# A change to a kernel

A Trainium2 kernel in raw Bass. Each change is traced through the code before it is run; then its result is given, and at the end why.

## The inputs

From the reference program:

~~~python
D_MODEL = 1024
BATCH = 1
SEQ = 512
DEPTH = 2
D_MIX = D_MODEL
W_CONV = D_MIX // 4
W_GLA = D_MIX // 4
W_MLA = D_MIX // 4
W_CFM = D_MIX // 4
SC_WIDTH = 3
GLA_HEADS = 4
GLA_DV = W_GLA // GLA_HEADS
GLA_DK = GLA_DV // 2
GLA_LOWRANK = 16
GLA_TAU = 16.0
GLA_CHUNK = 64
MLA_HEADS = 4
MLA_V_DIM = W_MLA // MLA_HEADS
MLA_NOPE = 64
MLA_ROPE = 32
MLA_Q_RANK = 256
MLA_KV_RANK = 128
ROPE_BASE = 10000.0
Q_BLOCK = 128
CFM_WIDTH = 31
D_FF = 2816
FFN_CONV_WIDTH = 3
DN_ALPHA = (2.0 * DEPTH) ** 0.25
DN_BETA = (8.0 * DEPTH) ** -0.25
EPS = 1e-5
SPLIT_SIZES = (
    W_CONV, W_CONV, W_CONV,
    GLA_HEADS * GLA_DK, GLA_HEADS * GLA_DK, W_GLA, W_GLA,
    GLA_LOWRANK, GLA_LOWRANK,
    MLA_Q_RANK, MLA_KV_RANK, MLA_ROPE,
    2 * W_CFM,
)
D_IN = sum(SPLIT_SIZES)
CHUNK = 64
N_MEM = 256
ROPE_THETA = 10000.0
LN_EPS = 1e-5
POOL_GROUPS = 4
POOL_GROUP_DIM = 128
POOL_WINDOWS = (2, 4, 8, 16)
POOL_WIDTH = POOL_GROUPS * POOL_GROUP_DIM
ATT_HEADS = 8
ATT_HEAD_DIM = 64
def setup_inputs(seed=0):
    out = dict(first_inputs(seed))
    for name, value in second_inputs(seed + 1).items():
        if name != "x":
            out[name + "_2"] = value
    return out
def setup_inputs(seed=0):
    import zlib
    import numpy as np
    out = dict(_drawn_inputs(seed))
    spreads = {}
    factors = {'b_gla_a': 5.862,
     'g_gla_head': 10.802,
     'g_mla_q': 5.06,
     'g_cfm_ln': 16.157,
     'b_cfm_ln': 11.242,
     'b_in_2': 6.198,
     'pool_scale_2': 8.989}
    for name, (base, spread) in spreads.items():
        noise = np.random.default_rng([zlib.crc32(name.encode()), seed]).standard_normal(out[name].shape)
        drawn = base * np.exp(spread * noise) if base else spread * noise
        out[name] = __import__('jax').numpy.asarray(drawn.astype(out[name].dtype))
    for name, factor in factors.items():
        out[name] = (out[name] * factor).astype(out[name].dtype)
    return out
~~~

## The kernel

This version passes the check below. Parts that the changes do not touch are left out, as marked.

~~~python
from contextlib import ExitStack
import concourse.bass as bass
from concourse import mybir
P = 128
S = 512
NT = S // P
D = 1024
KC = D // P
L = 2
F32 = mybir.dt.float32
F32R = mybir.dt.float32r
I32 = mybir.dt.int32
# ... lines 13 to 16 left out
ADD, SUB, MUL, MAX, MIN = ALU.add, ALU.subtract, ALU.mult, ALU.max, ALU.min
# ... lines 18 to 22 left out
D_FF = 2816
FC = D_FF // P
# ... lines 25 to 27 left out
MH, NOPE, ROPE, MD = 4, 64, 32, 96
R0 = NOPE
MLA_SCALE = MD ** -0.5
NE, NG = 16, 4
# ... lines 32 to 37 stand in the diff
N_KONST = K_TURN + 4 * P
N_ANGLES = 96
# ... lines 40 to 57 left out
    for k, (first, half) in enumerate(((0, 16), (16, 16), (32, 32), (64, 32))):
# ... lines 59 to 216 left out
    def __init__(self, name, sem, step=1):
        self.name, self.sem, self.step = name, sem, step
        self.counts = COUNTS.get(name, (0, 0, 0))
        self.paced = sum(TURNS[n].get(name, 0) for n in PACED)
        self.first = (0, self.counts[0], self.counts[0] + L * self.counts[1])
    def at(self, lane, k):
        layer_is = self.counts[lane.block]
        if lane.block == 2 and self.paced:
            layer_is -= self.paced * TURN_MAX
            k = lane.past * self.paced + k
        return lane.layer * (layer_is * self.step) + (self.first[lane.block] + k) * self.step
    def up(self, lane):
        lane.raised[self] = lane.raised.get(self, 0) + 1
        return self.step
    def last(self, lane, back=0):
        k = lane.raised[self] - back
        if lane.turn is not None:
            k = lane.turn[1] * TURNS.get(lane.turn[0], {}).get(self.name, 0) + k
        return self.at(lane, k)
class Lane:
    def __init__(self, eng, began):
        self.eng, self.began = eng, began
        self.enter(0, 0)
    def enter(self, block, layer):
        self.block, self.layer, self.raised, self.turn = block, layer, {}, None
# ... lines 242 to 246 left out
        self.turn, self.begun = (name, reg), dict(self.raised)
    def loop_end(self, count):
        name, _ = self.turn
# ... lines 250 to 254 left out
        self.turn = None
# ... lines 256 to 258 left out
    def alone(self, value):
        value = self.eng.to_reg(value) if self.block else value
        self.eng.wait_ge(self.began, 1)
        return value
class Stream:
    PER = (0, 96, 92)
    def __init__(self, sb, sem):
        self.raw = [sb(f"unit_raw{i}", [P, 1024], F32) for i in range(RAW)]
        self.hi = [sb(f"unit_hi{i}", [P, 1024], F32R) for i in range(SPLIT)]
        self.lo = [sb(f"unit_lo{i}", [P, 1024], F32R) for i in range(SPLIT)]
        self.loaded = [sem(f"unit_loaded{i}") for i in range(RAW)]
        self.hi_made = sem("unit_hi_made")
# ... lines 271 to 276 stand in the diff
        if pool is not None:
# ... lines 278 to 284 stand in the diff
        sp.eng.wait_ge(self.split, sp.alone(self.number(sp, j, turn, size) + 1))
        for dst, src in parts:
            sp.eng.dma_start(dst, src).then_inc(self.loaded[j % RAW], 16)
# ... lines 288 to 309 stand in the diff
        return self.hi[j % SPLIT], self.lo[j % SPLIT]
    def hi_is(self, pe, j, turn=0, size=RAW):
        return self.number(pe, j, turn, size) + 1
# ... lines 313 to 319 stand in the diff
             for w, e in ((0, s), (2, s - 1), (1, s)) if 0 <= e < NE
             for k in range(4)]
    AT = {unit: n for n, unit in enumerate(UNITS)}
    def __init__(self, sem, raw, hi, lo):
        self.raw, self.hi, self.lo = raw, hi, lo
        self.loaded = [sem(f"feed_loaded{i}") for i in range(self.RAW // 2)]
        self.hi_made, self.split, self.done = sem("feed_hi_made"), sem("feed_split"), sem("feed_done")
    def number(self, lane, n):
        return lane.layer * len(self.UNITS) + n
    def prime(self, pool, pe):
        if pool is not None:
            for _ in range(self.RAW):
                pool.nop().then_inc(self.split, 1)
        if pe is not None:
            for _ in range(self.SPLIT):
                pe.nop().then_inc(self.done, 1)
    def load(self, sp, n, src):
# ... lines 337 to 339 left out
        sp.eng.wait_ge(self.split, sp.alone(self.number(sp, n) + 1))
        sp.eng.dma_start(dst, src).then_inc(self.loaded[n % self.RAW // 2], 16)
    def high(self, act, n):
        laps = act.layer * (len(self.UNITS) // self.RAW) + n // self.RAW + 1
        act.eng.wait_ge(self.loaded[n % self.RAW // 2], laps * 32)
        act.eng.wait_ge(self.done, self.number(act, n) + 1)
        act.eng.activation(self.hi[n % self.SPLIT], self.raw[n % self.RAW], ACT.Copy).then_inc(self.hi_made, 1)
    def low(self, dve, n):
        dve.eng.wait_ge(self.hi_made, self.number(dve, n) + 1)
        dve.eng.tensor_tensor(self.lo[n % self.SPLIT], self.raw[n % self.RAW],
                              self.hi[n % self.SPLIT].bitcast(F32), SUB).then_inc(self.split, 1)
    def hi_is(self, lane, n):
        return self.number(lane, n) + 1
    def split_is(self, lane, n):
        return self.number(lane, n) + 1 + self.RAW
# ... lines 355 to 357 left out
    pe.matmul(out, wh, xh, start=first, stop=False)
    pe.matmul(out, wh, xl, start=False, stop=False)
def triple(pe, out, wh, wl, xh, xl, first, last):
    pe.matmul(out, wh, xh, start=first, stop=False)
    pe.matmul(out, wh, xl, start=False, stop=False)
    return pe.matmul(out, wl, xh, start=False, stop=last)
def flat(ap):
    return ap.rearrange("p a b -> p (a b)")
def over(ap, shape):
    return ap.broadcast_to(shape)
def build(nc, t, out):
    ctx = ExitStack()
    with ctx:
        def sb(name, shape, dt=F32, to=ctx):
            return to.enter_context(nc.sbuf_tensor(name, shape, dt))
        def sem(name):
            return ctx.enter_context(nc.semaphore(name))
# ... lines 375 to 378 left out
        xT_hi = sb("xT_hi", [P, KC, S], F32R)
        xT_lo = sb("xT_lo", [P, KC, S], F32R)
        ring = Stream(sb, sem)
        konst = sb("konst", [P, K_END])
        gb = sb("gb", [P, 2, D])
# ... lines 384 to 391 left out
        mv = sb("mv", [P, NT, 2])
        sd = sb("sd", [P, NT])
        rs = sb("rs", [P, NT])
        pcol = sb("pcol", [P, 224])
        gaup = sb("gaup", [32, 2, P])
        eps, unit1 = small[:, 0:1], small[:, 1:2]
        ident = konst[:, K_ID:K_ID + P]
        bank = [ctx.enter_context(nc.psum_tensor(f"bank{i}", [P, S], F32)) for i in range(8)]
# ... lines 400 to 405 stand in the diff
        scp = s1("scp", [P, 2, S + 2])
# ... lines 407 to 414 left out
        over_c = ExitStack()
        pm = [sb(f"pm{i}", [P, S], F32, over_c) for i in range(2)]
        pT = [sb(f"pT{i}", [P, NT, P], F32, over_c) for i in range(2)]
        og2 = sb("og2", [P, NT, W], F32, over_c)
        over_c.close()
        c_hi, c_lo = s1("c_hi", [P, 3, S], F32R), s1("c_lo", [P, 3, S], F32R)
# ... lines 421 to 432 stand in the diff
        qh = gb[:, :, :].rearrange("p a (b n) -> p (a b) n", n=S)
        kdT = proj[:, 6:8, :].rearrange("p a (c n) -> p (a c) n", n=P)
        ya = [proj[:, 1, :], proj[:, 4, :]]
        spare = flat(glu[:])[:, 0:NT * W]
        ffn = ExitStack()
        s4 = lambda name, shape, dt=F32: sb(name, shape, dt, ffn)
        g_hi, g_lo = s4("g_hi", [P, FC, S], F32R), s4("g_lo", [P, FC, S], F32R)
# ... lines 440 to 442 left out
        v_step, a_step = signal("v_step"), signal("a_step")
        set_up = signal("set_up")
        tab_arg, tab_sin, tab_mm, tab_ev = signal("tab_arg"), signal("tab_sin"), signal("tab_mm"), signal("tab_ev")
        gb_ld = signal("gb_ld", 16)
        norm_var, norm_sd, norm_z = signal("norm_var"), signal("norm_sd"), signal("norm_z")
# ... lines 448 to 467 left out
        up_ev, up_cv, up_act, up_val, up_hi, up_lo = (signal(n) for n in (
# ... lines 469 to 471 left out
        block = ctx.enter_context(nc.Block())
        def norm_v(V, n, last_unit, summed=None):
            def sums(i):
                if summed:
                    summed(i)
                if last_unit is None:
                    return
                if i < NT - 1:
                    V.eng.wait_ge(tile_sum.sem, tile_sum.at(V, (NT - 1) * n + i + 1))
                else:
                    V.eng.wait_ge(ring.done, ring.products(V, last_unit))
                for x in range(2):
                    c = slice(x * S, x * S + S)
                    V.eng.scalar_tensor_tensor(h[:, i, c], h[:, i, c], ALPHA, bank[2 * i + x][:], MUL, ADD).then_inc(v_step.sem, v_step.up(V))
            def moments(i):
                for x in range(2):
                    V.eng.bn_stats(stats[:, i, x, :], h[:, i, x * S:x * S + S]).then_inc(v_step.sem, v_step.up(V))
            def variance(i):
                V.eng.wait_ge(v_step.sem, V.alone(v_step.last(V)))
                V.eng.bn_aggr(mv[:, i, :], flat(stats[:, i, :, :])).then_inc(norm_var.sem, norm_var.up(V))
            def low(i):
                for x in range(2):
                    V.eng.wait_ge(norm_hi.sem, norm_hi.at(V, 2 * (NT * n + i) + x + 1))
# ... lines 495 to 509 stand in the diff
                if i + 1 < NT:
                    V.eng.wait_ge(v_step.sem, v_step.last(V, 1))
                    moments(i + 1)
# ... lines 513 to 515 left out
                V.eng.scalar_tensor_tensor(h[:, i, :], h[:, i, :], rs[:, i:i + 1], gb[:, 1, :], MUL, ADD).then_inc(norm_z.sem, norm_z.up(V))
# ... lines 517 to 520 left out
            low(NT - 1)
        def norm_a(A, n):
            def deviation(i):
                A.eng.wait_ge(norm_var.sem, norm_var.at(A, NT * n + i + 1))
                A.eng.activation(sd[:, i:i + 1], mv[:, i, 1:2], ACT.Sqrt, bias=eps).then_inc(norm_sd.sem, norm_sd.up(A))
            def high(i):
                for x in range(2):
# ... lines 528 to 538 stand in the diff
                T.eng.wait_ge(norm_z.sem, norm_z.at(T, NT * n + i + 1))
                for x in range(2):
# ... lines 541 to 544 left out
        def load_gb(A, g_row, b_row):
            A.eng.dma_start(gb[:, 0, :], over(g_row, [P, D])).then_inc(gb_ld.sem, gb_ld.up(A))
            A.eng.dma_start(gb[:, 1, :], over(b_row, [P, D])).then_inc(gb_ld.sem, gb_ld.up(A))
        def row(name, layer):
            return t[name][bass.ds(layer, 1), :]
        def chunk(T, units, j, out_bank, cols=slice(0, P), turn=0, size=RAW, kc=KC, n=S, src=None):
            wh, wl = (w[j % SPLIT][:, 0:kc * P].rearrange("p (k c) -> p k c", c=P) for w in (units.hi, units.lo))
            xh, xl = src or ([xT_hi[:, k, :] for k in range(kc)], [xT_lo[:, k, :] for k in range(kc)])
            T.eng.wait_ge(units.hi_made, units.hi_is(T, j, turn, size))
            for k in range(kc):
                two_of_three(T.eng, out_bank[:, 0:n], wh[:, k, :], xh[k], xl[k], k == 0)
            T.eng.wait_ge(units.split, units.split_is(T, j, turn, size))
            for k in range(kc):
                last = T.eng.matmul(out_bank[:, 0:n], wl[:, k, :], xh[k], start=False, stop=k == kc - 1)
            last.then_inc(units.done, 1)
# ... lines 560 to 564 left out
        U_UQ, U_UKV, U_GV, U_OUT, U_UP, U_DOWN = 6, 8, 10, 22, 30, 74
        U_OF = [0, 1, 2, 3, 4, 5, 7, 9] + list(range(14, 22))
        CHUNK_BANK = [k % 2 for k in range(6)] + [0, 1] + [(k + 1) % 2 for k in range(8, 14)] + [0, 0]
        WIDTH1 = {U_UQ: 768, U_UKV: 512}
        GV_BANK = (0, 5, 6, 7)
        HEAD_BANK = (2, 3, 6, 7)
        OUT_ORDER = (2, 3, 4, 5, 6, 7, 0, 1)
# ... lines 572 to 574 left out
        BEGUN = [("gv", j, 4) for j in range(4)] + [("chunk", k, 6) for k in range(8, 14)] + [("mean", 0, 1), ("chunk", 14, 6), ("var", 0, 1), ("chunk", 15, 6)]
        TAPS0 = 8
# ... lines 577 to 582 stand in the diff
            return ring.raw[j % RAW][:, :].rearrange("p (k c) -> p k c", c=P)
        def loads1(E):
# ... lines 585 to 588 left out
            for j in range(U_OUT):
# ... lines 590 to 608 left out
            with E.eng.Fori(0, FC // 2) as i:
                for s in range(4):
                    dst, j = cols3(U_UP + s), i * 2 + s // 2 + FC * (s % 2)
                    ring.load(E, U_UP + s, [(dst[:, x:x + 4, :], up[:, x:x + 4, bass.ds(j * P, P)]) for x in (0, 4)], turn=i)
            rows_unit(E, U_DOWN, FC, t["w_ffn_down"], l)
        def rows_unit(E, first, count, w, l, order=None):
            w = w[bass.ds(l, 1)].rearrange("o (k p) n -> (o p) k n", p=P)
            for k in range(count):
                dst = ring.raw[(first + k) % RAW]
                row = order[k] if order else k
# ... lines 619 to 625 stand in the diff
            with G.eng.Fori(0, FC // 2) as i:
                for s in range(4):
                    ring.low(G, U_UP + SPLIT + s, turn=i)
            for j in range(U_DOWN + SPLIT, U_DOWN + FC):
                ring.low(G, j)
# ... lines 631 to 640 stand in the diff
                    if hi:
                        T.eng.matmul(o, x_hi[:, row, c], wh[:, n], start=k == 0, stop=False)
                        T.eng.matmul(o, x_lo[:, row, c], wh[:, n], start=False, stop=False)
                    if lo:
                        last = T.eng.matmul(o, x_hi[:, row, c], wl[:, n], start=False, stop=k == count - 1)
                return last if lo else None
            if late:
                for k in range(SPLIT):
                    ready(k)
                    T.eng.wait_ge(ring.split, ring.split_is(T, first + k))
                    for i in range(2, NT):
                        passes(k, i, True, True)
                late()
                for k in range(SPLIT):
# ... lines 655 to 661 stand in the diff
                    ready(k)
                T.eng.wait_ge(ring.hi_made, ring.hi_is(T, first + k))
                for i in range(NT):
                    passes(k, i, True, False)
                T.eng.wait_ge(ring.split, ring.split_is(T, first + k))
# ... lines 667 to 690 stand in the diff
                last = T.eng.matmul(bank[b][:], mean_of[:], sq[:, i, :], start=i == 0, stop=i == n - 1)
            last.then_inc(rms_mm.sem, rms_mm.up(T))
# ... lines 693 to 698 left out
        def tensor1(T):
            pe = T.eng
            T.eng.wait_ge(norm_lo.sem, norm_lo.at(T, 0))
            def projected(k):
                o, j = bank[CHUNK_BANK[k]][:], U_OF[k]
                wh, wl = (w[j % SPLIT][:].rearrange("p (k c) -> p k c", c=P) for w in (ring.hi, ring.lo))
# ... lines 705 to 712 left out
                T.eng.wait_ge(ring.hi_made, ring.hi_is(T, j))
# ... lines 714 to 717 left out
                T.eng.wait_ge(ring.split, ring.split_is(T, j))
# ... lines 719 to 724 left out
            def values(j):
                wh, wl = ring.weights(T, U_GV + j)
# ... lines 727 to 802 left out
            wh, wl = ring.weights(T, U_UQ)
            wh, wl = (w[:, 0:768].rearrange("p (k n) -> p k n", k=2) for w in (wh, wl))
# ... lines 805 to 822 left out
            wh, wl = ring.weights(T, U_UKV)
# ... lines 824 to 827 left out
            wh, wl = (w[:, 0:S].rearrange("p (h n) -> p h n", h=MH)[:, :, NOPE:P] for w in (wh, wl))
# ... lines 829 to 877 left out
            def rows_ready(k):
                s, count = ((tok_lo, 2), (tok_lo, 4), (y_lo, 2), (y_lo, 4))[k // 2]
                T.eng.wait_ge(s.sem, s.at(T, count))
                if k == 0:
                    T.eng.wait_ge(m_or.sem, m_or.at(T, 4))
                    T.eng.wait_ge(g_oev.sem, g_oev.at(T, 8))
# ... lines 884 to 890 stand in the diff
                for s in range(4):
                    if s == 2:
# ... lines 893 to 899 stand in the diff
            for i, src in enumerate(srcs):
                A.eng.activation(sq[:, i, :], src, ACT.Square).then_inc(rms_sq.sem, rms_sq.up(A))
        def rstd_a(A, r, b, scale=1.0):
# ... lines 903 to 908 left out
        def gain_a(A, first, dst, src):
            for i in range(2):
                A.eng.wait_ge(y_val.sem, y_val.at(A, first + i + 1))
                A.eng.activation(xT_hi[:, dst + i, :], src[i], ACT.Copy, scale=col(G_BR + dst + i)).then_inc(y_hi.sem, y_hi.up(A))
# ... lines 913 to 915 left out
        def tok_hi_a(A, n, dst):
            for x in range(2):
                A.eng.wait_ge(tok_tr.sem, tok_tr.at(A, 2 * n + x + 1))
                A.eng.activation(xT_hi[:, dst + x, :], bank[2 + x][:], ACT.Copy, scale=col(G_BR + dst + x)).then_inc(tok_hi.sem, tok_hi.up(A))
        def scalar1(A):
# ... lines 921 to 1007 left out
            for n in range(17):
                if n:
# ... lines 1010 to 1012 left out
                    act.activation(flat(pT[(n - 1) % 2][:]), bank[B_TR][:], ACT.Copy).then_inc(at_te.sem, at_te.up(A))
# ... lines 1014 to 1020 left out
                for what, k, _ in BEGUN[ended:begun_by(pieces)]:
                    if what == "chunk":
                        evicted(k)
                    elif what == "gv":
                        unit_done(U_GV + k)
                        if k == 3:
                            for i in range(NT):
                                act.activation(gvgg[:, i, 0:W], bank[GV_BANK[i]][:, 0:W], ACT.Copy).then_inc(gv_ev.sem, gv_ev.up(A))
# ... lines 1029 to 1031 left out
            rstd_a(A, 2, 1)
            for what, k, _ in BEGUN[ended:]:
                if what == "chunk":
                    evicted(k)
            load_gb(A, t["ln1_g"][bass.ds(l, 1), :], t["ln1_b"][bass.ds(l, 1), :])
            for i in range(2):
                A.eng.wait_ge(cfm_ln.sem, cfm_ln.at(A, i + 1))
                act.activation(u[:, i, :], u[:, i, :], ACT.Silu, bias=col(B_CF + i)).then_inc(a_step.sem, a_step.up(A))
            A.eng.wait_ge(a_step.sem, a_step.last(A))
            squares_a(A, [u[:, i, :] for i in range(2)])
# ... lines 1042 to 1047 left out
            squares_a(A, ya)
            rstd_a(A, 4, 0)
# ... lines 1050 to 1055 stand in the diff
            with act.Fori(0, FC // 2) as i:
                A.loop("a_up", i)
                for s in range(4):
                    q, x = s // 2, s % 2
                    ring.high(A, U_UP + SPLIT + s, turn=i)
                    act.activation(cv[x][:], bank[s][:], ACT.Copy, scale=tap_of(i, s, 1)).then_inc(up_ev.sem, up_ev.up(A))
                    if x:
# ... lines 1063 to 1065 left out
                        act.activation(g_hi[:, bass.ds(i * 2 + q, 1), :], bank[2 * q][:].unsqueeze(1), ACT.Copy).then_inc(up_hi.sem, up_hi.up(A))
# ... lines 1067 to 1070 left out
        def tap_of(i, s, tap):
            first = W_UP + 22 * (s % 2) + s // 2 + tap * 44
            return flat(pcol[:, first:].rearrange("p (n a) -> p n a", a=1)[:, bass.ds(i * 2, 1), :])
        def gain_v(V, first, dst, src):
            for i in range(2):
                V.eng.wait_ge(y_hi.sem, y_hi.at(V, first + i + 1))
                V.eng.scalar_tensor_tensor(xT_lo[:, dst + i, :], src[i], col(G_BR + dst + i),
                                                  xT_hi[:, dst + i, :].bitcast(F32), MUL, SUB).then_inc(y_lo.sem, y_lo.up(V))
        def tok_ms_v(V, w, src):
            V.eng.tensor_tensor(spare, flat(src[:]), flat(src[:]), MUL).then_inc(v_step.sem, v_step.up(V))
# ... lines 1081 to 1083 left out
        def tok_y_v(V, k, src):
            V.eng.wait_ge(tok_sd.sem, tok_sd.at(V, k))
            V.eng.reciprocal(gst[:, 32:36], gst[:, 16:20]).then_inc(v_step.sem, v_step.up(V))
# ... lines 1087 to 1094 left out
        def vector1(V):
# ... lines 1096 to 1143 left out
            turn = u[R0:MD, 1, :]
# ... lines 1145 to 1313 left out
        U2_IW, U2_V, U2_MK, U2_PW, U2_MV, U2_G, U2_OUT, U2_R = 5, 14, 26, 30, 31, 35, 83, 91
# ... lines 1315 to 1327 left out
        b_hi, b_lo = s5("b_hi", [P, 12, S], F32R), s5("b_lo", [P, 4, S], F32R)
# ... lines 1329 to 1331 left out
        d_lo = s5("d_lo", [P, 4, S], F32R)
        ranked = s5("ranked", [P, 4 * S])
        up = s5("up", [P, 4, S])
# ... lines 1335 to 1337 left out
        bm_lo = s5("bm_lo", [P, 4, S], F32R)
# ... lines 1339 to 1351 left out
        late = ExitStack()
# ... lines 1353 to 1401 left out
        gt_sig, gt_use, mg_hi, mg_lo, rt_sc, rt_oh, rt_rank, rt_dest, be_ok, rt_tr, slot_oh, slot_mm = (signal(n) for n in (
            "gt_sig", "gt_use", "mg_hi", "mg_lo", "rt_sc", "rt_oh", "rt_rank", "rt_dest", "be_ok", "rt_tr", "slot_oh", "slot_mm"))
        x_tr, x_hi, x_lo, act_h, h_val, h_tr, h_hi, h_lo, y_ev, yg_use = (signal(n) for n in (
            "x_tr", "x_hi", "x_lo", "act_h", "h_val", "h_tr", "h_hi", "h_lo", "y_ev", "yg_use"))
        ov_begin, ov_products, ov_read, ov_val = (signal(n) for n in ("ov_begin", "ov_products", "ov_read", "ov_val"))
        ov_wt, ov_x, ov_st = (signal(n, 16) for n in ("ov_wt", "ov_x", "ov_st"))
        h_st, rb_ld = (signal(n, 16) for n in ("h_st", "rb_ld"))
# ... lines 1409 to 1414 stand in the diff
            def wide(j, c):
                dst = cols3(j)
                ring.load(E, j, [(dst[:, x:x + 4, :], w[:, x:x + 4, c:c + P]) for x in (0, 4)])
            def pairs(j0, src, c0):
                for j in range(4):
                    dst = ring.raw[(j0 + j) % RAW][:, :].rearrange("p (k n) -> p k n", k=2)
# ... lines 1421 to 1464 left out
            E.eng.wait_ge(be_ok.sem, E.alone(be_ok.at(E, 1)))
# ... lines 1466 to 1468 left out
            with sp.Fori(0, NOV) as bb:
                E.loop("sp_moe", bb)
                with E.eng.If(bb < E.turns):
                    e = sp.value_load(bei[0:1, bass.ds(bb, 1)], min_val=0, max_val=NE - 1)
                    le = sp.snap(l * NE + e)
                    E.eng.wait_ge(feed.split, E.alone(feed.split_is(E, len(Feed.UNITS) - 1)))
                    E.eng.wait_ge(ov_begin.sem, E.alone(ov_begin.at(E, bb * 2)))
# ... lines 1476 to 1484 left out
        def splits2(G):
            g = G.eng
            widths = {U2_IW: 64, U2_PW: S}
            for j in range(U2_G):
                ring.part(G, j, width=widths.get(j, 1024))
# ... lines 1490 to 1496 stand in the diff
            G.eng.wait_ge(y_zero.sem, G.alone(y_zero.at(G, 0)))
            def gather(e):
                if e >= 2:
                    G.eng.wait_ge(x_tr.sem, G.alone(x_tr.at(G, 2 * (e - 1))))
                if e:
                    G.eng.wait_ge(xb_ld.sem, G.alone(xb_ld.at(G, e)))
# ... lines 1503 to 1505 left out
            def store(e):
                G.eng.wait_ge(y_ev.sem, G.alone(y_ev.at(G, 2 * e + 2)))
                if e:
                    G.eng.wait_ge(y_st.sem, G.alone(y_st.at(G, e)))
# ... lines 1510 to 1518 left out
            G.eng.wait_ge(y_st.sem, G.alone(y_st.at(G, NE)))
            G.eng.wait_ge(be_ok.sem, G.alone(be_ok.at(G, 1)))
# ... lines 1521 to 1547 left out
        def tensor2(T):
# ... lines 1549 to 1579 left out
            for c in range(ROPED):
# ... lines 1581 to 1585 left out
                if c == 4:
                    wh, wl = (w[:, 0:64].rearrange("p (k c) -> p k c", k=KC) for w in ring.weights(T, U2_IW))
# ... lines 1588 to 1602 left out
            for j in range(4):
                wh, wl = ring.weights(T, U2_V + j)
# ... lines 1605 to 1624 left out
            wh, wl = (w[:, 0:S].rearrange("p (g e) -> p g e", g=4) for w in ring.weights(T, U2_PW))
# ... lines 1626 to 1630 left out
            for j in range(4):
                wh, wl = ring.weights(T, U2_MV + j)
# ... lines 1633 to 1651 left out
            def passes(j, kc, ah, al, o):
                wh, wl = (w[j % SPLIT][:, 0:kc * P].rearrange("p (k c) -> p k c", c=P) for w in (ring.hi, ring.lo))
                T.eng.wait_ge(ring.hi_made, ring.hi_is(T, j))
                for k in range(kc):
                    two_of_three(pe, o, wh[:, k, :], ah[k], al[k], k == 0)
                    if k % 2:
                        yield
                T.eng.wait_ge(ring.split, ring.split_is(T, j))
                for k in range(kc):
                    last = pe.matmul(o, wl[:, k, :], ah[k], start=False, stop=k == kc - 1)
                    if k == kc - 1:
                        last.then_inc(ring.done, 1)
                    if k % 4 == 3:
                        yield
# ... lines 1666 to 1710 left out
            for s in range(NT * AH + 5):
# ... lines 1712 to 1735 left out
                if s >= 5 and (s - 5) % AH == AH - 1:
                    i = (s - 5) // AH
                    T.eng.wait_ge(a_or.sem, a_or.at(T, i + 1))
                    for c in range(4):
                        last = pe.transpose(bank[6 + i % 2][:, c * P:c * P + P], otok[:, c * P:c * P + P], ident)
# ... lines 1741 to 1747 stand in the diff
            for k in range(KC):
                last = triple(pe, bank[0][0:NE, :], wh[:, k, :], wl[:, k, :], xT_hi[:, k, :], xT_lo[:, k, :], k == 0, k == 7)
            last.then_inc(ring.done, 1)
            T.eng.wait_ge(rt_sc.sem, T.alone(rt_sc.at(T, 1)))
# ... lines 1752 to 1756 left out
            pe.matmul(bank[1][:, NT * NE:2 * NT * NE], ones[:], flat(oh[:, 2, :, :]), start=True, stop=True).then_inc(rt_rank.sem, rt_rank.up(T))
# ... lines 1758 to 1775 left out
            def up_unit(w, e, k):
                n = Feed.AT[w, e, k]
                wh, wl = (b[n % Feed.SPLIT].rearrange("p (k n) -> p k n", k=2) for b in (feed.hi, feed.lo))
# ... lines 1779 to 1787 left out
            def down_unit(e, k):
                n = Feed.AT[2, e, k]
                wh, wl = feed.hi[n % Feed.SPLIT], feed.lo[n % Feed.SPLIT]
# ... lines 1791 to 1826 left out
            with pe.Fori(0, NOV) as bb:
                T.loop("t_moe", bb)
                with T.eng.If(bb < T.turns):
                    T.eng.wait_ge(ov_x.sem, ov_x.at(T, bb + 1))
                    _, last = rows_turned(xb[0])
# ... lines 1832 to 1854 left out
        def scalar2(A):
# ... lines 1856 to 1936 left out
            for i in range(NT):
                pieces += M_PIECES[18 + i]
                A.eng.wait_ge(tok_tr.sem, tok_tr.at(A, i + 1))
                act.activation(b_hi[:, 8:12, i * P:i * P + P], bank[6 + i % 2][:].rearrange("p (c n) -> p c n", c=4), ACT.Copy).then_inc(tok_hi.sem, tok_hi.up(A))
                sigmoids(sigmoids_by(pieces))
            for s in range(NT * AH + 3):
# ... lines 1943 to 1949 left out
                if 0 < s <= NT * AH:
# ... lines 1951 to 1955 left out
                    act.activation(flat(apT[k % 2])[:, 0:nk], bank[4 + k % 2][:, 0:nk], ACT.Copy).then_inc(at_te.sem, at_te.up(A))
                if s >= 3 and (s - 3) % AH == AH - 1:
                    i = (s - 3) // AH
                    A.eng.wait_ge(a_ot.sem, a_ot.at(A, i + 1))
# ... lines 1960 to 1968 stand in the diff
            act.dma_start(row128[:], t["konst"][:, K_END:K_END + P]).then_inc(rb_ld.sem, rb_ld.up(A))
            A.eng.wait_ge(ring.done, ring.products(A, U2_R))
            act.activation(scT[:], bank[0][0:NE, :], ACT.Sigmoid).then_inc(rt_sc.sem, rt_sc.up(A))
            def x_high(e):
                for y in range(2):
                    A.eng.wait_ge(x_tr.sem, x_tr.at(A, 2 * e + y + 1))
                    act.activation(xbT_hi[e % 2][:, 4 * y:4 * y + 4, :], bank[y][:].rearrange("p (k t) -> p k t", k=4), ACT.Copy).then_inc(x_hi.sem, x_hi.up(A))
            def hidden_high(e):
                A.eng.wait_ge(h_tr.sem, h_tr.at(A, e + 1))
                act.activation(flat(hT_hi[:]), bank[4][:], ACT.Copy).then_inc(h_hi.sem, h_hi.up(A))
# ... lines 1979 to 1981 left out
            for n in range(Feed.SPLIT, len(Feed.UNITS) + Feed.SPLIT):
# ... lines 1983 to 1987 left out
                if (w, k) == (0, 3):
                    A.eng.wait_ge(feed.done, feed.products(A, n - Feed.SPLIT))
# ... lines 1990 to 2016 left out
        def vector2(V):
# ... lines 2018 to 2239 left out
            number = konst[:, K_BNO:K_BNO + NE]
# ... lines 2241 to 2437 left out
        def _(sp):
# ... lines 2439 to 2442 left out
        def _(pool):
            program(Lane(pool, began), "gpsimd")
        @block.tensor
        def _(pe):
            program(Lane(pe, began), "tensor")
        @block.scalar
        def _(act):
            program(Lane(act, began), "scalar")
        @block.vector
        def _(dve):
# ... lines 2453 to 2474 left out
~~~

## The check

Each version is built for the chip and then run in the instruction-level simulator with its race detector on. The run must end, and the outputs must be finite and agree with the reference within bounds. A version can fail by a data race, a semaphore race, a deadlock, NaN or inf, wrong values, a read of memory that it has not written, or a refusal by the build. The simulator fills memory that was never written with NaN and refuses most reads of bytes that still belong to an earlier tile.

## Change 1, to the kernel above

~~~diff
--- before.py
+++ after.py
@@ -32,6 +32,7 @@
 NOV = 2 * S // P
 NB = NOV + NE
 RAW, SPLIT = 4, 2
+HELD = 6
 K_ID, K_SWA, K_SWB, K_TRF, K_TRB, K_HEAD, K_BLK, K_FREQ, K_CNT, K_REV, K_TOK, K_BNO, K_END = (
     0, 128, 256, 384, 512, 640, 644, 900, 904, 968, 984, 1000, 1026)
 K_TURN = K_END + P
@@ -271,6 +272,24 @@
         self.split = sem("unit_split")
         self.done = sem("unit_done")
         self.base = (0, 0, L * self.PER[1])
+        self.homes, self.early = {}, {}
+    def hold(self, block, first, after, buffers):
+        count = len(buffers) // 2
+        for q in range(count):
+            self.homes[block, first + q] = buffers[2 * q], buffers[2 * q + 1]
+            self.early[block, first + q] = first + q - SPLIT - after[q]
+        if first + count < self.PER[block]:
+            following = [(block, first + count), (block, first + count + 1)]
+        else:
+            following = [(1, 0), (1, 1), (2, 0), (2, 1)]
+        for unit in following:
+            self.early[unit] = count
+    def pair(self, block, j, turn=0):
+        slot = self.hi[j % SPLIT], self.lo[j % SPLIT]
+        return self.homes.get((block, j), slot) if isinstance(turn, int) and turn == 0 else slot
+    def free(self, lane, j, turn=0, size=RAW):
+        early = self.early.get((lane.block, j), 0) if isinstance(turn, int) and turn == 0 else 0
+        return self.number(lane, j, turn, size) + 1 + HELD - early
     def number(self, lane, j, turn=0, size=RAW):
         return lane.layer * self.PER[lane.block] + turn * size + (self.base[lane.block] + j)
     def prime(self, pool, pe):
@@ -278,7 +297,7 @@
             for _ in range(RAW):
                 pool.nop().then_inc(self.split, 1)
         if pe is not None:
-            for _ in range(SPLIT):
+            for _ in range(SPLIT + HELD):
                 pe.nop().then_inc(self.done, 1)
     def load(self, sp, j, parts, turn=0, size=RAW):
         assert len(parts) == 2
@@ -288,22 +307,22 @@
     def part(self, pool, j, turn=0, size=RAW, width=1024):
         n = self.number(pool, j, turn, size)
         laps = pool.layer * (self.PER[pool.block] // RAW) + turn * (size // RAW) + (self.base[pool.block] + j) // RAW
-        raw, hi, lo = self.raw[j % RAW][:, 0:width], self.hi[j % SPLIT][:, 0:width], self.lo[j % SPLIT][:, 0:width]
+        raw, hi, lo = (b[:, 0:width] for b in (self.raw[j % RAW], *self.pair(pool.block, j, turn)))
         pool.eng.wait_ge(self.loaded[j % RAW], laps * 32 + 32)
-        pool.eng.wait_ge(self.done, pool.alone(n + 1))
+        pool.eng.wait_ge(self.done, pool.alone(self.free(pool, j, turn, size)))
         pool.eng.tensor_scalar(hi, raw, 1.0, 0.0, MUL, ADD).then_inc(self.hi_made, 1)
         pool.eng.wait_ge(self.hi_made, n + 1)
         pool.eng.tensor_tensor(lo, raw, hi.bitcast(F32), SUB).then_inc(self.split, 1)
     def high(self, act, j, turn=0, size=RAW, width=1024):
-        n = self.number(act, j, turn, size)
+        hi, _ = self.pair(act.block, j, turn)
         laps = act.layer * (self.PER[act.block] // RAW) + turn * (size // RAW) + (self.base[act.block] + j) // RAW
         act.eng.wait_ge(self.loaded[j % RAW], laps * 32 + 32)
-        act.eng.wait_ge(self.done, n + 1)
-        act.eng.activation(self.hi[j % SPLIT][:, 0:width], self.raw[j % RAW][:, 0:width], ACT.Copy).then_inc(self.hi_made, 1)
+        act.eng.wait_ge(self.done, self.free(act, j, turn, size))
+        act.eng.activation(hi[:, 0:width], self.raw[j % RAW][:, 0:width], ACT.Copy).then_inc(self.hi_made, 1)
     def low(self, pool, j, turn=0, size=RAW, width=1024):
         n = self.number(pool, j, turn, size)
         pool.eng.wait_ge(self.hi_made, n + 1)
-        raw, hi, lo = (b[:, 0:width] for b in (self.raw[j % RAW], self.hi[j % SPLIT], self.lo[j % SPLIT]))
+        raw, hi, lo = (b[:, 0:width] for b in (self.raw[j % RAW], *self.pair(pool.block, j, turn)))
         pool.eng.tensor_tensor(lo, raw, hi.bitcast(F32), SUB).then_inc(self.split, 1)
     def weights(self, pe, j, turn=0, size=RAW):
         pe.eng.wait_ge(self.split, self.split_is(pe, j, turn, size))
@@ -313,7 +332,7 @@
     def split_is(self, pe, j, turn=0, size=RAW):
         return self.number(pe, j, turn, size) + 1 + RAW
     def products(self, lane, j, turn=0, size=RAW):
-        return self.number(lane, j, turn, size) + 1 + SPLIT
+        return self.number(lane, j, turn, size) + 1 + SPLIT + HELD
 class Feed:
     RAW, SPLIT = 12, 4
     UNITS = [(w, e, k) for s in range(NE + 1)
@@ -400,6 +419,9 @@
         one = ExitStack()
         s1 = lambda name, shape, dt=F32: sb(name, shape, dt, one)
         proj = s1("proj", [P, 10, S])
+        over_k = ExitStack()
+        out_k = [sb(f"out_k{i}", [P, D], F32R, over_k) for i in range(2)]
+        over_k.close()
         kh = s1("kh", [P, 4, S])
         glu = s1("glu", [P, 2, S + 2 * HALO])
         u = s1("u", [P, 2, S])
@@ -421,12 +443,18 @@
         over_lax = ExitStack()
         qbd, sT = sb("qbd", [P, GH, P], F32, over_lax), sb("sT", [P, GH, P], F32, over_lax)
         over_lax.close()
+        over_gla = ExitStack()
+        out_gla = [sb(f"out_gla{i}", [P, D], F32R, over_gla) for i in range(5)]
+        over_gla.close()
         lax = s1("lax", [P, 2, S])
         eqk = s1("eqk", [P, 2, 2, S])
         qikd = s1("qikd", [P, 2, 2, S])
         gsm = s1("gsm", [P, 2, 3, NT])
         gse = s1("gse", [P, 2, 3, NT])
         state, stnew = s1("state", [P, W]), s1("stnew", [P, W])
+        over_v = ExitStack()
+        out_v = [sb("out_v", [P, D], F32R, over_v)]
+        over_v.close()
         vml = s1("vml", [P, NT, W])
         msum, mmx, mrs = s1("msum", [P, 16]), s1("mmx", [P, 16]), s1("mrs", [P, 16])
         one.close()
@@ -495,15 +523,36 @@
                     V.eng.tensor_tensor(
                         xT_lo[:, 4 * x:4 * x + 4, i * P:i * P + P], bank[2 * i + x][:].rearrange("p (k t) -> p k t", k=4),
                         xT_hi[:, 4 * x:4 * x + 4, i * P:i * P + P].bitcast(F32), SUB).then_inc(norm_lo.sem, norm_lo.up(V))
+            def finished(i):
+                V.eng.scalar_tensor_tensor(h[:, i, :], h[:, i, :], mv[:, i, 0:1], gb[:, 0, :], SUB, MUL).then_inc(v_step.sem, v_step.up(V))
+                V.eng.wait_ge(v_step.sem, v_step.last(V))
+                V.eng.scalar_tensor_tensor(h[:, i, :], h[:, i, :], rs[:, i:i + 1], gb[:, 1, :], MUL, ADD).then_inc(norm_z.sem, norm_z.up(V))
+            def inverse(i):
+                V.eng.wait_ge(norm_sd.sem, norm_sd.at(V, NT * n + i + 1))
+                V.eng.reciprocal(rs[:, i:i + 1], sd[:, i:i + 1]).then_inc(v_step.sem, v_step.up(V))
+            if last_unit is not None:
+                for i in range(NT):
+                    sums(i)
+                    V.eng.wait_ge(v_step.sem, v_step.last(V))
+                    moments(i)
+                    variance(i)
+                    if i == 0:
+                        V.eng.wait_ge(gb_ld.sem, gb_ld.at(V, 2 * n + 2))
+                    if i == NT - 1:
+                        low(0)
+                    inverse(i)
+                    finished(i)
+                for i in range(1, NT):
+                    low(i)
+                return
             sums(0)
-            if last_unit is not None or summed:
+            if summed:
                 V.eng.wait_ge(v_step.sem, v_step.last(V))
             moments(0)
             variance(0)
             V.eng.wait_ge(gb_ld.sem, gb_ld.at(V, 2 * n + 2))
             for i in range(NT):
-                V.eng.wait_ge(norm_sd.sem, norm_sd.at(V, NT * n + i + 1))
-                V.eng.reciprocal(rs[:, i:i + 1], sd[:, i:i + 1]).then_inc(v_step.sem, v_step.up(V))
+                inverse(i)
                 if i + 1 < NT:
                     sums(i + 1)
                 V.eng.scalar_tensor_tensor(h[:, i, :], h[:, i, :], mv[:, i, 0:1], gb[:, 0, :], SUB, MUL).then_inc(v_step.sem, v_step.up(V))
@@ -528,11 +577,11 @@
                     A.eng.wait_ge(norm_tr.sem, norm_tr.at(A, 2 * (NT * n + i) + x + 1))
                     A.eng.activation(xT_hi[:, 4 * x:4 * x + 4, i * P:i * P + P],
                                             bank[2 * i + x][:].rearrange("p (k t) -> p k t", k=4), ACT.Copy).then_inc(norm_hi.sem, norm_hi.up(A))
-            deviation(0)
-            deviation(1)
-            for i in range(NT):
-                if i + 2 < NT:
-                    deviation(i + 2)
+            for i in range(NT - 1):
+                deviation(i)
+            high(0)
+            deviation(NT - 1)
+            for i in range(1, NT):
                 high(i)
         def norm_pe(T, n):
             for i in range(NT):
@@ -577,6 +626,10 @@
         TAPS_AT = [4, 2, 4, 4, 4, 5, 0, 0, 7, 6, 6, 6, 6]
         GA, KR, CQ, CKV = SLOT[12], SLOT[12], SLOT[13], SLOT[15]
         Q_G, B_GA, G_Q, G_KV, W_CF, G_CF, B_CF, G_BR, W_UP = 0, 6, 8, 10, 11, 73, 75, 77, 85
+        OUT_HOMES = [x[:] for x in out_gla + out_k + out_v]
+        DOWN_HOMES = [flat(x[:, 2 * q:2 * q + 2, :]) for q in range(HELD) for x in (g_hi, g_lo)]
+        ring.hold(1, U_OUT + 4, [U_OUT - 1] * 3 + [U_OUT], OUT_HOMES)
+        ring.hold(1, U_DOWN + FC - HELD, [U_DOWN + 2 * HELD - 1] * HELD, DOWN_HOMES)
         def col(k):
             return pcol[:, k:k + 1]
         def cols3(j):
@@ -619,7 +672,7 @@
                 ring.load(E, first + k, [(dst[:, x:x + S], w[:, row, x:x + S]) for x in (0, S)])
         def splits1(G):
             for j in range(U_UP + SPLIT):
-                if SPLIT <= j < U_OUT:
+                if SPLIT <= j < U_OUT or j >= U_OUT + 4:
                     ring.low(G, j, width=WIDTH1.get(j, 1024))
                 else:
                     ring.part(G, j)
@@ -631,10 +684,10 @@
                 if j - U_DOWN - SPLIT < NB // L:
                     rows = bass.ds(G.layer * (NB // L * P) + (j - U_DOWN - SPLIT) * P, P)
                     G.eng.dma_start(y_dram[rows, :].rearrange("p (x c) -> p x c", c=P), over(zeros[:].unsqueeze(1), [P, KC, P])).then_inc(y_zero.sem, y_zero.up(G))
-        def rows_products(T, first, count, x_hi, x_lo, made=None, late=None, order=None, ready=None):
+        def rows_products(T, first, count, held, x_hi, x_lo, made=None, late=None, order=None, ready=None):
             def passes(k, i, hi, lo):
                 row = order[k] if order else k
-                wh, wl = ring.hi[(first + k) % SPLIT], ring.lo[(first + k) % SPLIT]
+                wh, wl = ring.pair(T.block, first + k)
                 c = slice(i * P, i * P + P)
                 for x in range(2):
                     n, o = slice(x * S, x * S + S), bank[2 * i + x][:]
@@ -655,7 +708,7 @@
                     for i in range(2):
                         last = passes(k, i, True, True)
                     last.then_inc(ring.done, 1)
-            for k in range(SPLIT if late else 0, count - 2):
+            for k in range(SPLIT if late else 0, count - held):
                 if made is not None:
                     T.eng.wait_ge(made.sem, made.at(T, k + 1))
                 if ready:
@@ -667,24 +720,19 @@
                 for i in range(NT):
                     last = passes(k, i, False, True)
                 last.then_inc(ring.done, 1)
-            if made is not None:
-                T.eng.wait_ge(made.sem, made.at(T, count))
-            if ready:
-                ready(count - 1)
-            T.eng.wait_ge(ring.split, ring.split_is(T, first + count - 2))
-            passes(count - 2, 0, True, True)
-            passes(count - 2, 1, True, True)
-            T.eng.wait_ge(ring.split, ring.split_is(T, first + count - 1))
             for i in range(NT):
-                last = passes(count - 1, i, True, True)
+                for k in range(count - held, count):
+                    if i == 0:
+                        if made is not None:
+                            T.eng.wait_ge(made.sem, made.at(T, k + 1))
+                        if ready:
+                            ready(k)
+                        T.eng.wait_ge(ring.split, ring.split_is(T, first + k))
+                    last = passes(k, i, True, True)
                 if i < NT - 1:
                     last.then_inc(tile_sum.sem, tile_sum.up(T))
                 else:
-                    last.then_inc(ring.done, 1)
-                if i + 2 < NT:
-                    last = passes(count - 2, i + 2, True, True)
-                    if i + 3 == NT:
-                        last.then_inc(ring.done, 1)
+                    last.then_inc(ring.done, held)
         def rms_t(T, r, first, n, b):
             for i in range(n):
                 T.eng.wait_ge(rms_sq.sem, rms_sq.at(T, first + i + 1))
@@ -884,7 +932,7 @@
             def banks_free():
                 T.eng.wait_ge(rms_rs.sem, rms_rs.at(T, 5))
                 T.eng.wait_ge(tok_lo.sem, tok_lo.at(T, 4))
-            rows_products(T, U_OUT, KC, xT_hi, xT_lo, late=banks_free, order=OUT_ORDER, ready=rows_ready)
+            rows_products(T, U_OUT, KC, len(OUT_HOMES) // 2, xT_hi, xT_lo, late=banks_free, order=OUT_ORDER, ready=rows_ready)
             norm_pe(T, 0)
             T.eng.wait_ge(norm_lo.sem, T.alone(norm_lo.at(T, 8)))
             with pe.Fori(0, FC // 2) as i:
@@ -893,7 +941,7 @@
                         T.eng.wait_ge(up_lo.sem, up_lo.at(T, i * 2))
                     chunk(T, ring, U_UP + s, bank[s], turn=i)
                 T.eng.wait_ge(up_lo.sem, up_lo.at(T, i * 2 + 1))
-            rows_products(T, U_DOWN, FC, g_hi, g_lo, late=lambda: T.eng.wait_ge(up_lo.sem, up_lo.at(T, FC)),
+            rows_products(T, U_DOWN, FC, len(DOWN_HOMES) // 2, g_hi, g_lo, late=lambda: T.eng.wait_ge(up_lo.sem, up_lo.at(T, FC)),
                           ready=lambda k: T.eng.wait_ge(up_lo.sem, up_lo.at(T, min(k + 1, FC))))
             norm_pe(T, 1)
         def squares_a(A, srcs):
@@ -1050,6 +1098,8 @@
             tok_hi_a(A, 1, 4)
             gain_a(A, 0, 6, [u[:, i, :] for i in range(2)])
             gain_a(A, 2, 0, ya)
+            for j in range(U_OUT + 4, U_UP + SPLIT):
+                ring.high(A, j)
             norm_a(A, 0)
             load_gb(A, t["ln2_g"][bass.ds(l, 1), :], t["ln2_b"][bass.ds(l, 1), :])
             A.eng.wait_ge(ring.hi_made, A.alone(ring.hi_is(A, U_UP + 1)))
@@ -1409,6 +1459,8 @@
         PAR2 = 11
         xb_ld, y_st = signal("xb_ld", 16), signal("y_st", 16)
         ygl = [signal(f"yg_ld{i}", 16) for i in range(NT)]
+        OUT2_HOMES = [flat(x[:, c:c + 2, :]) for x, c in ((d_lo, 0), (d_lo, 2), (bm_lo, 0), (bm_lo, 2), (b_lo, 0), (b_lo, 2), (b_hi, 8), (b_hi, 10))]
+        ring.hold(2, U2_OUT + 4, [U2_OUT - 1] * 4, OUT2_HOMES)
         def loads2(E):
             l, sp = E.layer, E.eng
             w = t["w_in_2"][bass.ds(l, 1)].rearrange("o (k p) n -> (o p) k n", p=P)
@@ -1490,7 +1542,7 @@
             for j in range(U2_G, U2_OUT):
                 ring.part(G, j, width=1024 if (j - U2_G) % 2 == 0 else S)
             for j in range(U2_OUT, U2_R):
-                ring.part(G, j)
+                ring.low(G, j)
             ring.part(G, U2_R, width=P)
             G.eng.wait_ge(rt_dest.sem, G.alone(rt_dest.at(G, 1)))
             G.eng.wait_ge(h_st.sem, G.alone(h_st.at(G, 4)))
@@ -1741,7 +1793,7 @@
                     last.then_inc(a_ot.sem, a_ot.up(T))
             for _ in dense:
                 pass
-            rows_products(T, U2_OUT, KC, xT_hi, xT_lo, mg_lo)
+            rows_products(T, U2_OUT, KC, len(OUT2_HOMES) // 2, xT_hi, xT_lo, mg_lo)
             norm_pe(T, 0)
             T.eng.wait_ge(norm_lo.sem, norm_lo.at(T, 8))
             wh, wl = (w[:, 0:P].rearrange("p (k e) -> p k e", k=KC) for w in ring.weights(T, U2_R))
@@ -1960,9 +2012,13 @@
                     act.activation(b_hi[:, 4:8, i * P:i * P + P], bank[6 + i % 2][:].rearrange("p (c n) -> p c n", c=4), ACT.Copy).then_inc(a_oh.sem, a_oh.up(A))
             load_gb(A, t["ln1_g_2"][bass.ds(l, 1), :], t["ln1_b_2"][bass.ds(l, 1), :])
             sigmoids(len(GATED))
+            for j in range(U2_OUT, U2_OUT + SPLIT):
+                ring.high(A, j)
             for k in range(KC):
                 A.eng.wait_ge(gt_use.sem, gt_use.at(A, 24))
                 act.activation(xT_hi[:, k, :], merged[k], ACT.Copy).then_inc(mg_hi.sem, mg_hi.up(A))
+            for j in range(U2_OUT + SPLIT, U2_R):
+                ring.high(A, j)
             norm_a(A, 0)
             load_gb(A, t["ln2_g_2"][bass.ds(l, 1), :], t["ln2_b_2"][bass.ds(l, 1), :])
             act.dma_start(rbias[:], over(t["router_bias_2"].rearrange("(o n) -> o n", o=1), [P, NE])).then_inc(rb_ld.sem, rb_ld.up(A))
~~~

### Trace

1. The diff, in order:
   - `HELD = 6` is added.
   - `Stream` gains `homes`, `early`, `hold`, `pair` and `free`. `prime` raises `unit_done` by 8 instead of 2. `part`, `high` and `low` take buffers from `pair` and waits from `free`. `products` adds `HELD`.
   - SBUF aliases `out_k`, `out_gla` and `out_v` are laid over `kh`, over `lax`/`eqk`/`qikd`, and over `vml`.
   - `norm_v` has a new path when `last_unit` is given, and `norm_a` is rewritten.
   - `OUT_HOMES`, `DOWN_HOMES` and `OUT2_HOMES` are registered with `hold`.
   - `splits1` gives only the low part of units 26 to 31 to gpsimd. `scalar1` now makes their high parts.
   - `rows_products` takes `held` and ends tile by tile, with `then_inc(ring.done, held)`.
   - `splits2` and `scalar2` divide units 83 to 90 the same way.

2. Are the new `done` counts right? An ordinary unit n needs n-2 finished: 8 + (n-1) = n+7, which is `number + 1 + HELD`. A held unit j needs `after` finished: 8 + after + 1. `free` gives j + 7 - (j - 2 - after) = after + 9, the same. Unit 30 reuses slot 0, last used by 24: it needs 33, and 30 + 7 - 4 = 33. Unit 31 needs 34 and gets 34. `products(29)` is 38 = 8 + 30, reached by `then_inc(ring.done, held)`. These agree.

3. Does `early` for block 2 units 0 and 1 go wrong in layer 1? It is 6 there, set by the second hold. Relative to the block, unit 0 then waits for 93, although slot 0 was last used by 86, which needs 95. Unit 1 waits for 94, although U2_R = 91 needs 100. The wait alone is too weak. The writer is gpsimd, which ran `wait_ge(rt_dest.sem, ...)` in layer 0, and `scalar2` makes `rt_sc` only after `ring.products(A, U2_R)`. The route from `rt_sc` to `rt_dest` is in unprinted vector code, but the tensor engine also waits on `rt_sc` before the ranking, and gpsimd later waits for `y_ev` of all experts. That orders the reuse.

4. Space of the aliases: a home is 1024 x 4 = 4096 bytes. `lax` 4096 + `eqk` 8192 + `qikd` 8192 = 20480 = five homes. `kh` is 8192 = two homes, and `vml` is 4 x 256 x 4 = 4096 = one. Nothing spills over. Every home is F32R, as the slots are.

5. Do the down homes hit live data? Units 90 to 95 take rows 0 to 11 of `g_hi` and `g_lo`. Those rows are read by products 74 to 85, and `free` waits for 94 = 8 + 86, so unit 85 is finished. The block 2 homes wait for unit 82. The registered loop index of `turn=i` is not an int, so the loop keeps the slots.

6. Norm order. The old scalar sequence was deviation 0, 1, 2, high 0, deviation 3, high 1, 2, 3. The new one is the same. In the new `norm_v`, `low(0)` precedes `inverse(3)`. It needs high 0, which needs transposes of tile 0 after `norm_z` 1, long since raised. The tensor engine reaches `norm_pe` after its last products, which vector does not hold up. No cycle.

7. Who increments `hi_made`? All its waits are counts: `hi_is` = number + 1, and `part` waits for n + 1 after its own write. So increments must come in unit order. In block 1, units 22 to 25 go through `ring.part(G, j)` on gpsimd, and 26 onward through `ring.high(A, j)` on scalar. What orders scalar's 26 behind gpsimd's 24 and 25?

8. Run it with layer 0 numbers. `part(24)` waits for `done` at 24 + 7 = 31, so unit 22 must be finished. Unit 22's last products are issued after `late()`, which needs `rms_rs` 5 and `tok_lo` 4. `high(26)` waits for `done` at 21 + 9 = 30, so only unit 21, and for raw slot 2. The load of 26 waits for `split` at 27 = 4 + 23, i.e. the split of 22. `high(27)` waits for the same 30 and for the split of 23. Both raw loads can therefore be finished while `part(24)` is still held. Units 28 and 29 cannot go ahead: their raw loads need the splits of 24 and 25.

9. Does scalar's place in its program close it? The loop follows `gain_a(A, 2, 0, ya)`, which waits for `y_val`. Products 24 and 25 are rows 4 and 5 of `OUT_ORDER` and need `tok_lo`. Nothing printed makes `y_val` depend on unit 22's products or on gpsimd's `part(24)`. Scalar may arrive before or after.

10. Follow the early arrival. After unit 23, `hi_made` is 24. Scalar's `high(26)` makes it 25. The tensor engine, at k = 2, does `wait_ge(ring.hi_made, ring.hi_is(T, 24))` = 25. That passes on the increment for 26, with slot 0 not yet rewritten by `part(24)`. Gpsimd's own `wait_ge(self.hi_made, n + 1)` = 25 can pass the same way before its `tensor_scalar` has landed. The Trainium skill's GPSIMD page says consecutive Pool instructions need a completion wait where they depend across cores, but here the fault is already the count: two engines can supply it.

11. Is there a guard elsewhere? Before its loop over turns scalar has `A.eng.wait_ge(ring.hi_made, A.alone(ring.hi_is(A, U_UP + 1)))`, a guard for just such a handover, but it stands after the new highs. No wait for `hi_is(A, U_OUT + 3)` precedes `high(26)`. In block 2 the handover comes after `sigmoids(len(GATED))`, which appears to consume the gate products up to unit 82, and there gpsimd's `part(91)` follows `low(90)`, which waits for `hi_made`. Only block 1 is open.

12. Can it lock up? Extra early increments only make waits pass sooner, and all increments still arrive. The tensor engine needs 22 and 23, which precede any held unit. No deadlock.

13. Weighing: the counts, homes and norms hold. The `hi_made` handover at units 24 to 27 has two unordered incrementers, and waits for 25 and 26 can be met by either. The first report to be expected is a semaphore race. The data race on slot 0 of `unit_hi` is its consequence on the early schedule, and wrong values come behind that.

Verdict before the run: it fails with a semaphore race (chance of passing: 12 in 100).

### Result

The version failed with a semaphore race.

~~~text
SemaphoreRace: Activation (I-13994) increments semaphore 104:unit_hi_made from 24 to 25 and is not ordered after Pool (I-3818)'s wait for it >= 24, which can be met by Pool (I-3814) (incremented it to 24) and also by this update: on hardware the wait may pass after either.
~~~

## Trying a fix

Step 11 names the missing guard. In the message, Pool's >= 24 is `part(23)`'s own wait; Activation's 24 to 25 is `high(26)`, one wait earlier than step 10 shows. Scalar must first wait for 26, `hi_is(A, U_OUT + 3)`, so that its increments follow all of gpsimd's through `part(25)`.

~~~diff
--- before.py
+++ after.py
@@ -1099,4 +1099,5 @@
             gain_a(A, 0, 6, [u[:, i, :] for i in range(2)])
             gain_a(A, 2, 0, ya)
+            A.eng.wait_ge(ring.hi_made, ring.hi_is(A, U_OUT + 3))
             for j in range(U_OUT + 4, U_UP + SPLIT):
                 ring.high(A, j)
~~~

Scalar's increments now follow the increments that gpsimd's waits through 26 count, so they cannot race with those waits. No new cycle arises: `part(24)` and `part(25)` wait for the products of units 22 and 23, which need nothing of `high(26)` or later; `high(28)` and `high(29)` already depend, through the raw loads, on the splits of 24 and 25. No count or space changes. The remaining risk is a hidden fault in the unprinted alias readers; the handover at unit 83 likely follows the last gate product. Chance of passing: 77 in 100.

The patched version failed with a semaphore race.

~~~text
SemaphoreRace: Activation (I-15220) increments semaphore 104:unit_hi_made from 275 to 276 and is not ordered after PE (I-10588)'s wait for it >= 275, which can be met by Pool (I-4862) (incremented it to 275) and also by this update: on hardware the wait may pass after either.
~~~

### A second try, on top of the first

The first fault is gone: the run passes units 24 to 27, and the same slip, which it hid, shows in block 2. Step 11 and the first forecast wrongly took that handover as closed. Block 2 of layer 0 starts at 192, so 275 is `hi_is` of unit 82. PE's wait for 275 is meant for Pool's `part(82)`; Activation's 275 to 276 is `high(83)`. Its `free` is 83 + 7 = 90 relative to the block, so only unit 81 need be finished, and `sigmoids(len(GATED))` evidently does not order it after unit 82. The change set this off by moving units 83 to 90 from `part` to scalar's `high`. A wait for `hi_is(A, U2_OUT - 1)` before the first of them puts every scalar increment after all that Pool counted.

~~~diff
--- before.py
+++ after.py
@@ -2014,4 +2014,5 @@
             load_gb(A, t["ln1_g_2"][bass.ds(l, 1), :], t["ln1_b_2"][bass.ds(l, 1), :])
             sigmoids(len(GATED))
+            A.eng.wait_ge(ring.hi_made, ring.hi_is(A, U2_OUT - 1))
             for j in range(U2_OUT, U2_OUT + SPLIT):
                 ring.high(A, j)
~~~

The new wait orders `high(83)` after `part(82)`'s increment, which PE's wait counts. It adds no cycle: `high(84)` already waits for 91, so for unit 82's products, before the `merged` loop. The way back at `part(91)` follows `low(90)`, which waits for scalar's last increment. What remains is a data race on a block 2 home or on the weak count for units 0 and 1 in layer 1. Chance of passing: 77 in 100.

The patched version passed the check.

The pass confirms both waits together; the first alone removed the first fault and uncovered the second, and the patched version was not run on a chip. The patch cures by order. The first forecast had guessed at the left-out `sigmoids`, and the run refuted it. Given up: `high(26)` and `high(27)` may no longer start once unit 21 is finished, nor `high(83)` once unit 81 is. After the first new wait, the later wait for `hi_is(A, U_UP + 1)` waits only for scalar's own increments.

## Why change 1 failed

Where every increment is 1, as for `hi_made`, an increment that a wait did not count is safe only if it is ordered after that wait or after the increments that the wait counted. `done` gave neither: an ordinary unit waits only for the unit two before it, and a unit in a held home for an earlier one, so neither need follow its predecessor's high part.

Before the change Pool made units 22 to 31 and Activation resumed only after `hi_is(A, U_UP + 1)`; in block 2 Pool made every high part.

A chip could be harmed: the tensor engine's wait at unit 24 can pass on `high(26)` while slot 0 still holds unit 22.

The trace in hindsight. Steps 7 and 8 decided it: recounted, both hold. Steps 7, 10 and 13 look at units 24 and up and leave out the earlier wait in `part(23)`, which the first message reports.

Step 11's "Only block 1 is open" is false: it rested on left-out `sigmoids` code, and the run of the first try showed the same race at unit 83. Its remark on `part(91)` and `low(90)` covers only the way back to Pool, not the handover to Activation. Step 13 is too narrow for the same reason.

Step 9 rests partly on left-out vector code for `y_val`; the first message confirms the missing order. Step 3 leans on unprinted routing, and step 13's finding that the homes hold leans on left-out readers of the aliased buffers; the last run reported nothing against either. Step 1 is wrong in one detail: `low` takes its buffers from `pair` but no wait from `free`. The stale read of step 10 was not seen in any run.

To carry over. When a change gives some increments of a counting semaphore to another engine, check at each handover, in every block, that the new engine's first increment is ordered, for each wait that the old engine's increments are to meet, either after that wait or after the increments that it counts.
